# Mixture-of-experts phase: gathers interleaved with the gate projection, output gate applied before the scatter, and normalisation of the second token tile moved to the scalar engine

A Trainium2 kernel in raw Bass, reviewed for correctness before it was run.

## The reference

~~~python
import math
import jax, jax.numpy as jnp
from jax import lax
import numpy as np
D_MODEL = 2048
BATCH = 1
SEQ = 256
DEPTH = 1
D_MIX = D_MODEL
D_DIFF = D_MIX // 2
D_HGRN = D_MIX - D_DIFF
DIFF_HEAD_DIM = 128
DIFF_QK_DIM = DIFF_HEAD_DIM // 2
N_DIFF_HEADS = D_DIFF // DIFF_HEAD_DIM
HGRN_HEAD_DIM = 128
N_HGRN_HEADS = D_HGRN // HGRN_HEAD_DIM
HGRN_CHUNK = 64
Q_BLOCK = 128
NUM_BUCKETS = 32
MAX_DISTANCE = 128
N_EXPERTS = 16
N_GROUPS = 4
EXPERTS_PER_GROUP = N_EXPERTS // N_GROUPS
TOP_K = 2
D_EXPERT = D_MODEL // 4
N_MOD = 6
EPS = 1e-6
IN_COLS = 3 * D_DIFF + 4 * D_HGRN
SPLITS = [D_DIFF, 2 * D_DIFF, 3 * D_DIFF, 3 * D_DIFF + D_HGRN, 3 * D_DIFF + 2 * D_HGRN, 3 * D_DIFF + 3 * D_HGRN]
kernel_name = "hybrid_diffattn_hgrn2_groupedmoe_adaln"
def rms_norm(x, g):
    xf = x.astype(jnp.float32)
    y = xf * lax.rsqrt(jnp.mean(xf * xf, axis=-1, keepdims=True) + EPS)
    return (y * g.astype(jnp.float32)).astype(x.dtype)
def t5_bucket(n):
    max_exact = NUM_BUCKETS // 2
    nf = jnp.maximum(n, 1).astype(jnp.float32)
    large = max_exact + (jnp.log(nf / max_exact) / math.log(MAX_DISTANCE / max_exact)
                         * (NUM_BUCKETS - max_exact)).astype(jnp.int32)
    large = jnp.minimum(large, NUM_BUCKETS - 1)
    return jnp.where(n < max_exact, n, large)
def diff_attention(q, k, v, rel_table, lam, lambda_init, subln_g):
    B, S = q.shape[0], q.shape[1]
    nb = S // Q_BLOCK
    H2 = 2 * N_DIFF_HEADS
    qf = q.astype(jnp.float32) * (DIFF_QK_DIM ** -0.5)
    kf = k.astype(jnp.float32)
    vf = v.astype(jnp.float32)
    lam = lam.astype(jnp.float32)
    q_blocks = qf.reshape(B, nb, Q_BLOCK, H2, DIFF_QK_DIM).transpose(1, 0, 2, 3, 4)
    kpos = jnp.arange(S)
    def one_block(args):
        qb, blk = args
        qpos = blk * Q_BLOCK + jnp.arange(Q_BLOCK)
        rel = qpos[:, None] - kpos[None, :]
        causal = rel >= 0
        bias = rel_table.astype(jnp.float32)[t5_bucket(jnp.maximum(rel, 0))]
        s = jnp.einsum('bqhd,bkhd->bhqk', qb, kf) + bias.transpose(2, 0, 1)[None]
        s = jnp.where(causal[None, None], s, -1e30)
        p = jax.nn.softmax(s, axis=-1).reshape(B, N_DIFF_HEADS, 2, Q_BLOCK, S)
        a = p[:, :, 0] - lam * p[:, :, 1]
        return jnp.einsum('bhqk,bkhd->bqhd', a, vf)
    o = lax.map(one_block, (q_blocks, jnp.arange(nb)))
    o = o.transpose(1, 0, 2, 3, 4).reshape(B, S, N_DIFF_HEADS, DIFF_HEAD_DIM)
    o = rms_norm(o, subln_g) * (1.0 - lambda_init)
    return o.reshape(B, S, D_DIFF)
def hgrn2(q, f_raw, v, g, lb, norm_g):
    B, S, _ = q.shape
    H, dk, C = N_HGRN_HEADS, HGRN_HEAD_DIM, HGRN_CHUNK
    nc = S // C
    lbf = lb.astype(jnp.float32)
    fr = f_raw.astype(jnp.float32)
    f = lbf + (1.0 - lbf) * jax.nn.sigmoid(fr)
    log_f = jnp.log(jnp.maximum(f, jnp.finfo(jnp.float32).tiny))
    k = (1.0 - lbf) * jax.nn.sigmoid(-fr)
    def chunks(t):
        return t.astype(jnp.float32).reshape(B, nc, C, H, dk).transpose(1, 0, 3, 2, 4)
    xs = (chunks(q), chunks(k), chunks(v), chunks(log_f))
    causal = jnp.tril(jnp.ones((C, C), dtype=bool))[:, :, None]
    def step(state, inp):
        qc, kc, vc, lc = inp
        b = jnp.cumsum(lc, axis=2)
        b_end = b[:, :, -1:, :]
        o_inter = jnp.einsum('bhtd,bhdv->bhtv', qc * jnp.exp(b), state)
        rel = b[:, :, :, None, :] - b[:, :, None, :, :]
        decay = jnp.where(causal, jnp.exp(jnp.minimum(rel, 0.0)), 0.0)
        scores = jnp.einsum('bhtd,bhsd,bhtsd->bhts', qc, kc, decay)
        o_intra = jnp.einsum('bhts,bhsv->bhtv', scores, vc)
        new_state = (jnp.exp(b_end[:, :, 0, :])[..., None] * state
                     + jnp.einsum('bhsd,bhsv->bhdv', kc * jnp.exp(b_end - b), vc))
        return new_state, o_inter + o_intra
    state0 = jnp.zeros((B, H, dk, dk), jnp.float32)
    _, o = lax.scan(step, state0, xs)
    o = o.transpose(1, 0, 3, 2, 4).reshape(B, S, H, dk)
    o = rms_norm(o, norm_g).reshape(B, S, D_HGRN)
    return o * jax.nn.silu(g.astype(jnp.float32))
def grouped_moe(h, w_router, b_router, w_gate, w_up, w_down):
    B, S, D = h.shape
    t = h.reshape(B * S, D)
    logits = (t @ w_router).astype(jnp.float32) + b_router.astype(jnp.float32)
    probs = jax.nn.softmax(logits, axis=-1)
    grouped = probs.reshape(-1, N_GROUPS, EXPERTS_PER_GROUP)
    group_score = lax.top_k(grouped, TOP_K)[0].sum(-1)
    group_sel = jnp.argmax(group_score, axis=-1)
    expert_mask = jnp.repeat(jax.nn.one_hot(group_sel, N_GROUPS, dtype=jnp.bool_), EXPERTS_PER_GROUP, axis=-1)
    masked = jnp.where(expert_mask, probs, -1.0)
    top_vals, top_idx = lax.top_k(masked, TOP_K)
    weights = top_vals / jnp.sum(top_vals, axis=-1, keepdims=True)
    gates = jnp.sum(jax.nn.one_hot(top_idx, N_EXPERTS, dtype=jnp.float32) * weights[..., None], axis=-2)
    hg = jnp.einsum('td,edf->tef', t, w_gate)
    hu = jnp.einsum('td,edf->tef', t, w_up)
    act = jax.nn.silu(hg) * hu * gates[..., None].astype(hg.dtype)
    y = jnp.einsum('tef,efd->td', act, w_down)
    return y.reshape(B, S, D)
def setup_inputs(seed: int = 0) -> dict:
    key = jax.random.key(seed)
    ks = jax.random.split(key, 24)
    f32 = jnp.float32
    nrm = lambda k, shape, s: jax.random.normal(k, shape, f32) * s
    return {
        "x": nrm(ks[0], (BATCH, SEQ, D_MODEL), 1.0),
        "c": nrm(ks[1], (BATCH, D_MODEL), 1.0),
        "w_in": nrm(ks[2], (DEPTH, D_MODEL, IN_COLS), D_MODEL ** -0.5),
        "w_out": nrm(ks[3], (DEPTH, D_MIX, D_MODEL), D_MIX ** -0.5),
        "attn_norm": 1.0 + nrm(ks[4], (DEPTH, D_MODEL), 0.02),
        "ffn_norm": 1.0 + nrm(ks[5], (DEPTH, D_MODEL), 0.02),
        "w_ada": nrm(ks[6], (DEPTH, D_MODEL, N_MOD * D_MODEL), 0.2 * D_MODEL ** -0.5),
        "b_ada": nrm(ks[7], (DEPTH, N_MOD * D_MODEL), 0.02),
        "lambda_q1": nrm(ks[8], (DEPTH, DIFF_QK_DIM), 0.1),
        "lambda_k1": nrm(ks[9], (DEPTH, DIFF_QK_DIM), 0.1),
        "lambda_q2": nrm(ks[10], (DEPTH, DIFF_QK_DIM), 0.1),
        "lambda_k2": nrm(ks[11], (DEPTH, DIFF_QK_DIM), 0.1),
        "diff_subln": 1.0 + nrm(ks[12], (DEPTH, DIFF_HEAD_DIM), 0.02),
        "hgrn_lb": 1.0 + nrm(ks[13], (DEPTH, D_HGRN), 0.1),
        "hgrn_norm": 1.0 + nrm(ks[14], (DEPTH, HGRN_HEAD_DIM), 0.02),
        "rel_bias": nrm(ks[15], (NUM_BUCKETS, 2 * N_DIFF_HEADS), 0.5),
        "w_router": nrm(ks[16], (D_MODEL, N_EXPERTS), D_MODEL ** -0.5),
        "b_router": nrm(ks[17], (N_EXPERTS,), 0.01),
        "w_gate": nrm(ks[18], (DEPTH, N_EXPERTS, D_MODEL, D_EXPERT), D_MODEL ** -0.5),
        "w_up": nrm(ks[19], (DEPTH, N_EXPERTS, D_MODEL, D_EXPERT), D_MODEL ** -0.5),
        "w_down": nrm(ks[20], (DEPTH, N_EXPERTS, D_EXPERT, D_MODEL), D_EXPERT ** -0.5),
        "final_norm": 1.0 + nrm(ks[21], (D_MODEL,), 0.02),
    }
def reference(x, c, w_in, w_out, attn_norm, ffn_norm, w_ada, b_ada, lambda_q1, lambda_k1, lambda_q2, lambda_k2,
              diff_subln, hgrn_lb, hgrn_norm, rel_bias, w_router, b_router, w_gate, w_up, w_down, final_norm):
    B, S, _ = x.shape
    lb_soft = jax.nn.softmax(hgrn_lb.astype(jnp.float32), axis=0)
    lower_bounds = jnp.maximum(jnp.cumsum(lb_soft, axis=0) - lb_soft[0:1], 0.0)
    c_act = jax.nn.silu(c)
    for l in range(DEPTH):
        mod = c_act @ w_ada[l] + b_ada[l]
        shift1, scale1, gate1, shift2, scale2, gate2 = jnp.split(mod, N_MOD, axis=-1)
        h = rms_norm(x, attn_norm[l]) * (1.0 + scale1[:, None]) + shift1[:, None]
        proj = h @ w_in[l]
        qd, kd, vd, qh, fh, ih, gh = jnp.split(proj, SPLITS, axis=-1)
        lambda_init = 0.8 - 0.6 * math.exp(-0.3 * l)
        lam = (jnp.exp(jnp.sum(lambda_q1[l].astype(jnp.float32) * lambda_k1[l].astype(jnp.float32)))
               - jnp.exp(jnp.sum(lambda_q2[l].astype(jnp.float32) * lambda_k2[l].astype(jnp.float32)))
               + lambda_init)
        attn_out = diff_attention(qd.reshape(B, S, 2 * N_DIFF_HEADS, DIFF_QK_DIM),
                                  kd.reshape(B, S, 2 * N_DIFF_HEADS, DIFF_QK_DIM),
                                  vd.reshape(B, S, N_DIFF_HEADS, DIFF_HEAD_DIM),
                                  rel_bias, lam, lambda_init, diff_subln[l])
        hgrn_out = hgrn2(qh, fh, ih, gh, lower_bounds[l], hgrn_norm[l])
        mixed = jnp.concatenate([attn_out.astype(h.dtype), hgrn_out.astype(h.dtype)], axis=-1) @ w_out[l]
        x = x + gate1[:, None] * mixed
        h2 = rms_norm(x, ffn_norm[l]) * (1.0 + scale2[:, None]) + shift2[:, None]
        x = x + gate2[:, None] * grouped_moe(h2, w_router, b_router, w_gate[l], w_up[l], w_down[l])
    return rms_norm(x, final_norm)
_drawn_inputs = setup_inputs
def setup_inputs(seed=0):
    import zlib
    import numpy as np
    out = dict(_drawn_inputs(seed))
    spreads = {}
    factors = {'attn_norm': 8.0,
     'ffn_norm': 4.635,
     'lambda_q1': 5.792,
     'lambda_k1': 8.0,
     'lambda_q2': 8.0,
     'lambda_k2': 3.996,
     'diff_subln': 8.0,
     'hgrn_norm': 8.0,
     'b_router': 8.0,
     'final_norm': 2.761}
    for name, (base, spread) in spreads.items():
        noise = np.random.default_rng([zlib.crc32(name.encode()), seed]).standard_normal(out[name].shape)
        drawn = base * np.exp(spread * noise) if base else spread * noise
        out[name] = __import__('jax').numpy.asarray(drawn.astype(out[name].dtype))
    for name, factor in factors.items():
        out[name] = (out[name] * factor).astype(out[name].dtype)
    return out
~~~

## The kernel before

This version passed the check below.

Parts that the change does not touch are left out, as marked.

~~~python
import math
from contextlib import ExitStack
import numpy as np
import concourse.bass as bass
from concourse import mybir
F32 = mybir.dt.float32
I32 = mybir.dt.int32
U8 = mybir.dt.uint8
ALU = mybir.AluOpType
ACT = mybir.ActivationFunctionType
AX = mybir.AxisListType.X
P = 128
D = 2048
SEQ = 256
NT = SEQ // P
KT = D // P
PANEL = 512
NP_D = D // PANEL
HD = 128
D_DIFF = D // 2
D_HGRN = D - D_DIFF
NH = D_DIFF // HD
GH = PANEL // HD
NG = NH // GH
QK = HD // 2
CHUNK = 64
BUCKETS = 32
MAX_DISTANCE = 128
NE = 16
NGRP = 4
EPG = NE // NGRP
DE = D // 4
FT = DE // P
CAP = P // 2
NPAIR = NE // 2
ROUNDS = SEQ // CAP
EPS = 1e-6
LAMBDA_INIT = 0.8 - 0.6 * math.exp(-0.3 * 0)
CLAMP = 87.0
SPLIT = 2.0 ** -63
TINY = float(np.finfo(np.float32).tiny)
BIAS_W = 3 * P
COL_QD, COL_KD, COL_VD = 0, D_DIFF, 2 * D_DIFF
COL_QH = 3 * D_DIFF
COL_FH, COL_IH, COL_GH = COL_QH + D_HGRN, COL_QH + 2 * D_HGRN, COL_QH + 3 * D_HGRN
LEVELS = [0, 32, 16, 8, 4, 2, 1, 64]
PER_HGRN, PER_DIFF, PER_EXPERTS = 27 + 4 * 14, 24 + 3 * 14, 11
ROW_C, ROW_AN, ROW_FN, ROW_LB, ROW_SUB, ROW_HN, N_ROWS = 0, 16, 32, 48, 56, 57, 58
def shape_constants():
    n = np.arange(P)
    ident = np.eye(P, dtype=np.float32)
    before = (n[:, None] < n[None, :]).astype(np.float32)
    slot = np.broadcast_to(np.tile(np.arange(CAP), 2)[None, :], (P, P)).astype(np.float32)
    rank = np.broadcast_to(np.concatenate([NE - np.arange(NE), NGRP - np.arange(NGRP)])[None, :], (P, NE + NGRP))
    consts = np.concatenate([ident, before, slot, rank.astype(np.float32)], axis=1)
    masks = []
    for half in LEVELS:
        if half == 0:
            m = n[:, None] == n[None, :]
# ... lines 60 to 73 left out
class Chain:
    def __init__(self, eng, sem):
        self.eng, self.sem, self.n, self.turns = eng, sem, 0, 0
    def step(self, ins):
        ins.then_inc(self.sem, 1)
        self.n += 1
    def wait(self):
        self.eng.wait_ge(self.sem, self.turns + self.n)
    def link(self, ins):
        self.step(ins)
        self.wait()
    def enter(self, i, per):
        self.before, self.per, self.outer = self.n, per, self.turns
# ... lines 87 to 91 left out
def build_program(nc, x, c, w_in, w_out, attn_norm, ffn_norm, w_ada, b_ada, lambda_q1, lambda_k1, lambda_q2,
                  lambda_k2, diff_subln, hgrn_lb, hgrn_norm, rel_bias, w_router, b_router, w_gate, w_up, w_down,
                  final_norm, consts, masks, onehot, out):
    with ExitStack() as ctx:
        def sb(name, shape, dt=F32):
            return ctx.enter_context(nc.sbuf_tensor(name, shape, dt))
        def sem(name):
            return ctx.enter_context(nc.semaphore(name))
        SLOT = 8 * PANEL
# ... lines 101 to 153 left out
        tmp = work[:, 4608:5120]
        arow = [sb("arow", [P, PANEL])[:, :], work[:, 6656:7168]]
        xn = mixT[:, :, :].rearrange("p k t -> p (k t)").rearrange("p (m n) -> p m n", m=NT)
        xn2 = hT[:, :, :].rearrange("p k t -> p (k t)").rearrange("p (m n) -> p m n", m=NT)
        h2T = mixT
        xe = work[:, 0:2048].rearrange("p (k s) -> p k s", k=KT)
        ys = work[:, 2048:4096]
        sel = work[:, 4096:4352].rearrange("p (m s) -> p m s", m=NT)
        selg = work[:, 4352:4608].rearrange("p (m s) -> p m s", m=NT)
        selT = work[:, 4608:4864]
        hid = work[:, 4864:5376]
        hidT = work[:, 5376:5888].rearrange("p (f s) -> p f s", f=FT)
        ytmp = work[:, 5888:6400]
        fnorm = gates_bc[:, 0:D]
        wr = work[:, 0:KT * 32].rearrange("p (k e) -> p k e", k=KT)
        lt = work[:, KT * 32:KT * 32 + SEQ]
        rt = work[:, 1024:1536]
        def rview(n, w):
            return rt[:, n:n + w]
        logit = rview(0, 32).rearrange("p (m e) -> p m e", m=NT)
        prob = rview(64, 32).rearrange("p (m e) -> p m e", m=NT)
        pair1 = rview(96, 48).rearrange("p (g q) -> p g q", q=6)
        gsc = rview(144, 8)
        gtmp = rview(152, 8)
        msk4 = rview(160, 8)
# ... lines 179 to 185 left out
        bias_rows = nc.dram_tensor("bias_rows", (2 * NH, BIAS_W), F32, kind="Internal")
        bank = [ctx.enter_context(nc.psum_tensor(f"bank{b}", [P, PANEL], F32)) for b in range(8)]
# ... lines 188 to 227 left out
        wout_done, wout_read = sem("w_out_bank_done"), sem("w_out_bank_read")
        res_ready = sem("residual_chunk_ready")
        wr_loaded = sem("router_loaded")
        rt_pe, rt_act, rt_dve = sem("router_pe"), sem("router_act"), sem("router_dve")
        chosen_ready = sem("experts_chosen")
        routed = sem("routed")
        m_full = [sem(f"gather{b}_full") for b in range(2)]
        m_read = [sem(f"gather{b}_read") for b in range(2)]
        sel_ready = sem("selection_ready")
        gate_done, up_done = sem("gate_done"), sem("up_done")
        gate_clamped, gate_exp = sem("gate_clamped"), sem("gate_exp")
        hid_ready = sem("hidden_ready")
        y_done, y_act, y_dve = sem("down_done"), sem("down_copied_act"), sem("down_copied_vec")
        sc_done, sc_read = sem("scatter_done"), sem("scatter_read")
        fn_loaded = sem("final_norm_loaded")
        moe_out = sem("moe_out")
        out_ready, out_saved = sem("out_ready"), sem("out_saved")
        c_dve, c_pool, c_rounds = sem("vector_steps"), sem("gpsimd_steps"), sem("vector_round_steps")
        block = ctx.enter_context(nc.Block())
        ADA0 = 4
        WIN_G, WIN_A = 3 * GH + NT, 2 * GH + NT
        WIN_ALL = NG * (WIN_G + WIN_A)
        AUX_G = 8
        AUX_A = AUX_G + 6 * NG
        AUX_O = AUX_A + 9 * NG
        HX_G = [11, 10]
        HX_A = 6
# ... lines 255 to 257 left out
        GIVEN = 1
# ... lines 259 to 261 left out
        def _(sp):
            for signal in given:
                sp.sem_inc(signal, GIVEN)
            for m in range(NT):
                sp.dma_start(res[:, m, :], x[m * P:(m + 1) * P, :]).then_inc(s_x, 16)
            small = lambda dst, src: sp.dma_start(dst, src).then_inc(s_small, 16)
            for n, v in enumerate((lambda_q1, lambda_q2, lambda_k1, lambda_k2)):
# ... lines 269 to 273 left out
            def load(w, s, half, col, row=None):
                sp.dma_start(panelv(s), w_rows(w, (half if row is None else row) * 8 * P, col)).then_inc(full[s], 16)
            with sp.Fori(0, ADA0) as i:
                for pair, done in ((0, ada_a), (1, ada_b)):
                    col = (2 * i + pair) * PANEL
                    sp.wait_ge(free[2 * pair], GIVEN + i)
                    load(w_ada, 2 * pair, 0, col)
                    sp.wait_ge(done, GIVEN + i)
                    load(w_ada, 2 * pair + 1, 1, col)
            with sp.Fori(0, NG) as i:
# ... lines 284 to 291 left out
            for n, col in enumerate((2 * D, 5 * D)):
                sp.dma_start(gates_bc[:, n * D:(n + 1) * D], b_ada[0:1, col:col + D].to_broadcast([P, D])).then_inc(s_bload, 16)
            with sp.Fori(0, NG) as j:
                for t, (wcol, nbanks) in enumerate(((COL_QD, 0), (COL_KD, GH), (COL_VD, 2 * GH))):
# ... lines 296 to 317 left out
            def expert_loads(n, e, first):
# ... lines 319 to 331 left out
                for k, (w, q, s, released, value) in enumerate(plan):
# ... lines 333 to 336 left out
                    for a in range(2):
                        if w is None:
                            sp.dma_start(dsd(s, a), kdn(q, a)).then_inc(efull[s], 16)
                        else:
                            sp.dma_start(dst(s, a), kin(w, q, a)).then_inc(efull[s], 16)
            n_slot0 = ADA0 + 7 * NG + 3
            expert_loads(0, 0, True)
# ... lines 344 to 351 left out
            for m in range(NT):
                for a, at in enumerate((slice(0, D // 2), slice(D // 2, D))):
                    sp.wait_ge(out_ready, 2 * m + a + 1)
                    sp.dma_start(out[m * P:(m + 1) * P, at], res[:, m, at]).then_inc(out_saved, 16)
            sp.wait_ge(out_saved, 16 * 2 * NT)
        @block.gpsimd
# ... lines 358 to 418 left out
        def _(pe):
# ... lines 420 to 534 left out
            with pe.Fori(0, NG) as i:
# ... lines 536 to 542 left out
                def outputs(h):
# ... lines 544 to 550 left out
                    mm(o[:, P:SEQ], vv[:, 0, :], sc_off[:, h * P:(h + 1) * P], stop=False)
                    mm(o[:, P:SEQ], vv[:, 1, :], sc_diag[:, h * SEQ + P:(h + 1) * SEQ], start=False).then_inc(hx_full[b], 1)
                levels = [lambda lv=lv: level(i, lv) for lv in range(8)]
                beside = [[], [nop, lambda: turn_ada(0, u0)],
# ... lines 555 to 565 left out
            def scores(j, h):
                for s in range(2):
                    pe.wait_ge(hx_read[s], GIVEN + hx_base[s] + HX_A * j + h)
                for s in range(2):
                    r = slice(s * QK, (s + 1) * QK)
                    q, k = heads(qd)[r, h, :], heads(kd)[r, h, :]
                    mm(hx[s][:, 0:SEQ], q[:, P:SEQ], k)
                    mm(hx[s][:, SEQ:SEQ + P], q[:, 0:P], k[:, 0:P]).then_inc(hx_full[s], 1)
            def probs_T(j, h, use):
                pe.wait_ge(a_ready, GH * j + h + 1)
# ... lines 576 to 579 left out
            with pe.Fori(0, NG) as j:
# ... lines 581 to 600 left out
                for h in range(GH):
# ... lines 602 to 607 left out
                    mm(o[:, P:SEQ], vv[:, 0, :], aT[:, h, P:2 * P], stop=False)
                    mm(o[:, P:SEQ], vv[:, 1, :], aT[:, h, 2 * P:3 * P], start=False).then_inc(hx_full[b], 1)
                norm_sums([hx_base[b] + HX_A * j + 4 for b in range(2)], a0 + 7, osq_d)
            def out_project(n, s, filled, read):
                pe.wait_ge(win_read, GIVEN + WIN_ALL)
                pe.wait_ge(wout_read, read)
                for half in range(2):
                    pe.wait_ge(full[s + half], filled)
                    if half:
                        pe.wait_ge(diff_out, GIVEN + NG)
# ... lines 618 to 636 left out
            out_project(3, 2, 16 * (used + 3), 4)
            pe.wait_ge(xn_ready, 2 * NT)
            pe.wait_ge(aux_read, GIVEN + AUX_O + 2)
            pe.wait_ge(wout_read, 8)
# ... lines 641 to 653 left out
            for m in range(NT):
                ins = pe.transpose(bank[1][:, m * P:(m + 1) * P], lt[:, m * P:(m + 1) * P], ident)
            ins.then_inc(rt_pe, 1)
            pe.wait_ge(chosen_ready, 1)
            mm(bank[2][:, 0:NE], before, chosen[:, 0, :])
            mm(bank[2][:, NE:2 * NE], ones[:, :], chosen[:, 0, :], stop=False)
            mm(bank[2][:, NE:2 * NE], before, chosen[:, 1, :], start=False)
            mm(bank[2][:, 2 * NE:3 * NE], ones[:, :], chosen[:, 0, :], stop=False)
            mm(bank[2][:, 2 * NE:3 * NE], ones[:, :], chosen[:, 1, :], start=False).then_inc(rt_pe, 1)
            def experts(n, r):
                half = [slice(0, CAP), slice(CAP, P)]
                pe.wait_ge(sel_ready, n + r + 1)
                for j in range(4):
                    b = j % 2
                    pe.wait_ge(m_read[b], GIVEN + 3 * n + j // 2)
                    for kk in range(4):
                        k = 4 * j + kk
                        for m in range(NT):
                            ins = mm(hx[b][:, kk * P:(kk + 1) * P], xn2[:, m, k * P:(k + 1) * P], sel[:, m, :],
                                     start=m == 0, stop=m == NT - 1)
                    ins.then_inc(m_full[b], 1)
                pe.wait_ge(m_read[0], GIVEN + 3 * n + 2)
                for m in range(NT):
                    ins = pe.transpose(hx[0][:, m * P:(m + 1) * P], selg[:, m, :], ident)
                ins.then_inc(m_full[0], 1)
                for o, slots, fills, done in ((acc, (0, 1, 2, 3), (1, 1, 1, 1), gate_done), (aux, (4, 5, 6, 1), (1, 1, 1, 2), up_done)):
                    pe.wait_ge(hid_ready, GIVEN + n)
                    for q, (s, f) in enumerate(zip(slots, fills)):
                        pe.wait_ge(efull[s], 32 * (n + 1 if s in (0, 6) else 2 * n + f))
                        if o is acc:
                            pe.wait_ge(m_read[q % 2], GIVEN + 3 * n + q // 2 + 1)
                        wp = slotv(s).rearrange("p (e k n) -> p e k n", e=2, k=4)
                        for kk in range(4):
                            k = 4 * q + kk
                            for e in range(2):
                                ins = mm(o[half[e], :], xe[:, k, half[e]], wp[:, e, kk, :], start=k == 0, stop=k == KT - 1)
                        ins.then_inc(done if q == 3 else efree[s], 1)
                pe.wait_ge(hid_ready, GIVEN + n + 1)
                pe.wait_ge(m_read[1], GIVEN + 3 * n + 2)
                for f in range(FT):
                    ins = pe.transpose(hx[1][:, f * P:(f + 1) * P], hid[:, f * P:(f + 1) * P], ident)
                ins.then_inc(m_full[1], 1)
                pe.wait_ge(m_read[1], GIVEN + 3 * n + 3)
                pe.wait_ge(sc_read, GIVEN + 8 * n)
                for f, s in enumerate((2, 3, 4, 5)):
                    pe.wait_ge(efull[s], 32 * (2 * n + 2))
                    wp = ring[:, s, :].rearrange("p (e n) -> p e n", e=2)
                    for dc in range(NP_D):
                        for e in range(2):
                            ins = mm(pw[dc][half[e], :], hidT[:, f, half[e]], wp[:, e, dc * PANEL:(dc + 1) * PANEL],
                                     start=f == 0, stop=f == FT - 1)
                        if f == FT - 1:
                            ins.then_inc(y_done, 1)
                    if f < FT - 1:
                        ins.then_inc(efree[s], 1)
                pe.wait_ge(m_read[0], GIVEN + 3 * n + 3)
                pe.wait_ge(y_act, 2 * n + 2)
                pe.wait_ge(y_dve, 2 * n + 2)
                for m in range(NT):
                    for dc in range(NP_D):
                        if m:
                            pe.wait_ge(sc_read, GIVEN + 8 * n + dc + 1)
                        mm(pw[dc][:, :], selT[:, m * P:(m + 1) * P], ys[:, dc * PANEL:(dc + 1) * PANEL]).then_inc(sc_done, 1)
            with pe.Fori(0, NPAIR) as i:
                experts(i, 0)
            pe.wait_ge(routed, 1)
            most = pe.value_load(count_i[0:1, 0:1], min_val=0, max_val=SEQ)
            with pe.If(most > CAP):
                with pe.Fori(1, ROUNDS) as r:
                    with pe.Fori(0, NPAIR) as i:
                        experts(r * NPAIR + i, r)
        @block.scalar
        def _(act):
# ... lines 727 to 738 left out
            for m in range(NT):
                act.activation(xn[:, m, :], res[:, m, :], ACT.Square, accum_out=stat[:, m:m + 1]).then_inc(sumsq, 1)
            act.wait_ge(pre_t, 1)
            act.activation(cols[:, :], aux[:, 0:N_ROWS], ACT.Copy).then_inc(pre_v, 1)
            act.wait_ge(pre_v, 1)
            act.activation(stat[:, 24:24 + KT], cols[:, ROW_C:ROW_C + KT], ACT.Exp, scale=-1.0).then_inc(pre_v, 1)
            act.wait_ge(pre_t, 2)
            act.activation(bcols[:, :], acc[:, 0:64], ACT.Copy).then_inc(pre_v, 1)
            act.wait_ge(pre_t, 3)
            act.activation(work[0:2 * NH, 6656:6656 + BIAS_W], hx[1][0:2 * NH, 0:BIAS_W], ACT.Copy).then_inc(brow_ready, 1)
            act.wait_ge(pre_d, 1)
            act.activation(lams[0:1, 2:4], lams[0:1, 0:2], ACT.Exp).then_inc(pre_v, 1)
            act.wait_ge(pre_d, 2)
            act.activation(lb[:, 1, :], lb[:, 0, :], ACT.Exp).then_inc(pre_v, 1)
            act.wait_ge(pre_t, 4)
            act.activation(stat[:, 4:5], hx[0][:, 0:1], ACT.Copy, scale=-1.0).then_inc(pre_v, 1)
            for q in range(0, KT // 2, 2):
                act.wait_ge(xt_full, q + 1)
                act.activation(hT[:, 2 * q:2 * q + 2, :].rearrange("p k t -> p (k t)"), pw[q % 4][:, :], ACT.Copy).then_inc(xt_a, 1)
            def copy_row(done, value):
                act.wait_ge(done, GIVEN + value)
                act.activation(arow[0], acc[:, :], ACT.Copy).then_inc(ada_copied, 1)
            with act.Fori(0, ADA0) as i:
                copy_row(ada_a, i + 1)
# ... lines 763 to 770 left out
            def copy_banks(w0, dst):
                for b in range(GH):
                    act.wait_ge(win_done, GIVEN + w0 + b + 1)
                    act.activation(dst[:, b * SEQ:(b + 1) * SEQ], pw[b][:, 0:SEQ], ACT.Copy).then_inc(win_read, 1)
            def copy_queries(w0, dst):
                for b in range(GH):
                    act.wait_ge(win_done, GIVEN + w0 + b + 1)
                    act.activation(dst[:, b * SEQ:(b + 1) * SEQ].rearrange("p (c n) -> p c n", n=P),
                                   backwards(pw[b][:, 0:SEQ]), ACT.Copy, scale=float(QK) ** -0.5).then_inc(win_read, 1)
            def copy_values(w0, dst):
                for m in range(NT):
                    act.wait_ge(win_done, GIVEN + w0 + m + 1)
                    act.activation(toks(dst)[:, m, :], pw[m][:, :], ACT.Copy).then_inc(win_read, 1)
            def head_outputs(used, dst, square):
                for h in range(GH):
# ... lines 786 to 788 left out
                    act.activation(dst[:, at], hx[b][:, 0:SEQ], ACT.Copy)
                    act.activation(square[:, at], hx[b][:, 0:SEQ], ACT.Square).then_inc(hx_read[b], 1)
            def rstd(read, n, src, dst):
                act.wait_ge(aux_read, GIVEN + read)
                act.activation(dst, src, ACT.Ln).then_inc(or_log, 1)
                act.wait_ge(or_log, n + 1)
                act.activation(dst, dst, ACT.Exp, scale=-0.5).then_inc(or_ready, 1)
            with act.Fori(0, NG) as i:
                w0 = WIN_G * i
                act.wait_ge(hgrn_out, GIVEN + i)
                copy_banks(w0, dbuf[0])
                act.wait_ge(f_clamped, i + 1)
                act.activation(zbuf[0], dbuf[1], ACT.Exp, scale=-1.0).then_inc(f_exp, 1)
                act.wait_ge(f_split, i + 1)
                act.activation(zbuf[0], dbuf[1], ACT.Ln).then_inc(f_log, 1)
                act.activation(zbuf[1], dbuf[0], ACT.Ln, scale=1.0 / SPLIT).then_inc(f_log, 1)
                copy_banks(w0 + GH, qh)
                for lv, n in enumerate(LEVELS[1:] + [P]):
# ... lines 807 to 823 left out
                act.wait_ge(g_clamped, i + 1)
                act.activation(zbuf[1], zbuf[1], ACT.Exp, scale=-1.0).then_inc(g_exp, 1)
                rstd(AUX_G + 6 * i + 5, i, dbuf[0], dbuf[1])
            act.wait_ge(hgrn_out, GIVEN + NG)
            with act.Fori(0, NG) as j:
# ... lines 829 to 833 left out
                def probs_forward(h):
                    act.wait_ge(aux_full, a0 + 4 + h)
                    act.activation(aT[:, h, :].rearrange("p (c n) -> p c n", n=P), backwards(aux[:, 0:3 * P]),
                                   ACT.Copy).then_inc(aux_read, 1)
                for h in range(GH):
                    act.wait_ge(max_ready, GH * j + h + 1)
# ... lines 840 to 848 left out
                copy_values(w0 + 2 * GH, vd)
                act.wait_ge(a_ready, GH * j + GH)
                head_outputs([hx_base[b] + HX_A * j + 4 for b in range(2)], odb, osq_d)
                rstd(a0 + 9, NG + j, rs_d, rs_d)
            act.wait_ge(diff_out, GIVEN + NG)
            act.wait_ge(wr_zeroed, 1)
            act.dma_start(wr[:, :, 0:NE], w_router.rearrange("(k p) e -> p k e", p=P)).then_inc(wr_loaded, 16)
            for q in range(NT * NP_D):
                n, m = q // NT, q % NT
                act.wait_ge(res_ready, q + 1)
                act.activation(ring[:, 4, q * PANEL:(q + 1) * PANEL], res[:, m, n * PANEL:(n + 1) * PANEL], ACT.Square,
                               accum_out=stat[:, 52 + m * NP_D + n:53 + m * NP_D + n]).then_inc(sumsq, 1)
            for q in range(0, KT // 2, 2):
                act.wait_ge(xt_full, KT // 2 + q + 1)
                for k in (2 * q, 2 * q + 1):
                    ins = act.activation(h2T[:, k, :], bank[q][:, (k % 2) * SEQ:(k % 2 + 1) * SEQ], ACT.Identity,
                                         scale=a_mul[:, KT + k:KT + k + 1], bias=mod[:, 2 * KT + k:2 * KT + k + 1])
                ins.then_inc(xt_a, 1)
            act.wait_ge(wout_read, NT * NP_D)
            act.dma_start(fnorm, final_norm.rearrange("(o d) -> o d", o=1).to_broadcast([P, D])).then_inc(fn_loaded, 16)
            act.wait_ge(rt_pe, 1)
            act.activation(lt, bank[0][:, 0:SEQ], ACT.Copy).then_inc(rt_act, 1)
            act.wait_ge(rt_dve, 1)
            act.activation(prob, prob, ACT.Exp).then_inc(rt_act, 1)
            def experts(n):
                for j in (0, 2):
                    act.wait_ge(m_full[0], 3 * n + j // 2 + 1)
                    for kk in range(4):
                        k = 4 * j + kk
                        ins = act.activation(xe[:, k, :], hx[0][:, kk * P:(kk + 1) * P], ACT.Identity,
                                             scale=a_mul[:, KT + k:KT + k + 1], bias=mod[:, 2 * KT + k:2 * KT + k + 1])
                    ins.then_inc(m_read[0], 1)
                act.wait_ge(m_full[0], 3 * n + 3)
                act.activation(selT, hx[0][:, 0:SEQ], ACT.Copy).then_inc(m_read[0], 1)
                act.wait_ge(gate_clamped, n + 1)
                act.activation(hid, hid, ACT.Exp, scale=-1.0).then_inc(gate_exp, 1)
                act.wait_ge(m_full[1], 3 * n + 3)
                act.activation(hidT[:, :, :], hx[1][:, :].rearrange("p (f s) -> p f s", f=FT), ACT.Copy).then_inc(m_read[1], 1)
                for dc in range(2):
                    act.wait_ge(y_done, 4 * n + dc + 1)
                    act.activation(ys[:, dc * PANEL:(dc + 1) * PANEL], pw[dc][:, :], ACT.Copy).then_inc(y_act, 1)
            with act.Fori(0, NPAIR) as i:
                experts(i)
            act.wait_ge(routed, 1)
            most = act.value_load(count_i[0:1, 0:1], min_val=0, max_val=SEQ)
            with act.If(most > CAP):
                with act.Fori(1, ROUNDS) as r:
                    with act.Fori(0, NPAIR) as i:
                        experts(r * NPAIR + i)
            act.wait_ge(moe_out, 1)
            for m in range(NT):
                act.activation(xn2[:, m, :], res[:, m, :], ACT.Square, accum_out=stat[:, m:m + 1]).then_inc(sumsq, 1)
        @block.vector
        def _(dve):
# ... lines 903 to 914 left out
            dve.wait_ge(sumsq, NT)
            ts(stat[:, 2:4], stat[:, 0:2], 1.0 / D, EPS, ALU.mult, ALU.add).then_inc(var_ready, 1)
            dve.wait_ge(s_small, 16 * 17)
            dve.tensor_copy(msk[:, :, :].rearrange("p l n -> p (l n)"), work[:, 0:len(LEVELS) * P]).then_inc(mask_ready, 1)
            ch.link(tt(lam[0:1, 0:2, :], lam[0:1, 0:2, :], lam[0:1, 2:4, :], ALU.mult))
            dve.reduce_sum(lams[0:1, 0:2], lam[0:1, 0:2, :], axis=AX).then_inc(pre_d, 1)
            dve.wait_ge(rstd_ready, 1)
            for m in range(NT):
                ts(xn[:, m, :], res[:, m, :], stat[:, 2 + m:3 + m], None, ALU.mult).then_inc(xn_ready, 1)
            dve.wait_ge(pre_v, 1)
            lbc = cols[:, ROW_LB:ROW_LB + NH]
# ... lines 926 to 940 left out
            for q in range(1, KT // 2, 2):
                dve.wait_ge(xt_full, q + 1)
                dve.tensor_copy(hT[:, 2 * q:2 * q + 2, :].rearrange("p k t -> p (k t)"), pw[q % 4][:, :]).then_inc(xt_v, 1)
            def sum_columns(use, col):
                dve.wait_ge(aux_full, use + 1)
# ... lines 946 to 982 left out
            with dve.Fori(0, NG) as i:
# ... lines 984 to 994 left out
                for h in range(GH):
# ... lines 996 to 998 left out
                    ch.step(ts(dbuf[0][:, at], zbuf[1][:, at], lb[:, 0, bass.ds(hd, 1)], lb[:, 4, bass.ds(hd, 1)], ALU.mult, ALU.add))
                ch.wait()
                ts(dbuf[1], dbuf[0], SPLIT, None, ALU.max)
                ts(dbuf[0], dbuf[0], TINY, SPLIT, ALU.max, ALU.min).then_inc(f_split, 1)
# ... lines 1003 to 1014 left out
                def keep(level):
                    for b in range(2):
                        dve.wait_ge(hx_full[b], HX_G[b] * i + level + 1)
                        dst = sc_diag[:, b * 4 * P:(b + 1) * 4 * P].rearrange("p (q n) -> p q n", n=P)
                        ch.step(dve.memset(waiter[:, 2 * level + b:2 * level + b + 1], 0.0))
                        own = msk[:, level:level + 1, :].to_broadcast([P, 4, P])
                        dve.copy_predicated(dst, own, hx[b][:, :].rearrange("p (q n) -> p q n", n=P)).then_inc(hx_read[b], 1)
                halves = LEVELS[1:] + [P]
                dve.wait_ge(mask_ready, 1)
# ... lines 1024 to 1034 left out
                dve.wait_ge(hx_full[0], HX_G[0] * i + 9)
                dve.tensor_copy(sc_off, hx[0][:, :]).then_inc(hx_read[0], 1)
                sum_columns(u0 + 2, 2 * KT + 16 * i + 8)
                sum_panel(n0 + 3, 1, u0 + 2)
                for q in range(2):
                    dve.wait_ge(aux_full, u0 + 4 + q)
                    ts(dbuf[0][:, q * PANEL:(q + 1) * PANEL], aux[:, :], EPS, None, ALU.add).then_inc(aux_read, 1)
                dve.wait_ge(win_read, GIVEN + w0 + WIN_G)
                ts(zbuf[1], gh, -CLAMP, None, ALU.max).then_inc(g_clamped, 1)
# ... lines 1044 to 1055 left out
            def add_gate(use, col):
                dve.wait_ge(aux_full, use + 1)
                g = gates_bc[:, bass.ds(col, PANEL)]
                tt(g, aux[:, :], g, ALU.add).then_inc(aux_read, 1)
            with dve.Fori(0, NG) as j:
                ch.enter(j, PER_DIFF)
# ... lines 1062 to 1068 left out
                def biased(h):
# ... lines 1070 to 1073 left out
                    for s in range(2):
                        dve.wait_ge(hx_full[s], hx_base[s] + HX_A * j + h + 1)
                        tt(sbuf[:, b, s, :], hx[s][:, 0:3 * P], bias[:, b, s, :], ALU.add).then_inc(hx_read[s], 1)
                    for s in range(2):
                        dve.wait_ge(hx_read[s], GIVEN + hx_base[s] + HX_A * j + h + 1)
# ... lines 1079 to 1081 left out
                def mixed(h):
# ... lines 1083 to 1088 left out
                    for q, (at, n) in enumerate(((0, SEQ), (SEQ, P))):
                        ch.step(ts(amix[:, at:at + n], sbuf[:, b, 1, at:at + n], hstat[:, b, 5 + 2 * q:6 + 2 * q], None, ALU.mult))
                    ch.wait()
                    for q, (at, n) in enumerate(((0, SEQ), (SEQ, P))):
                        ins = stt(amix[:, at:at + n], sbuf[:, b, 0, at:at + n], hstat[:, b, 4 + 2 * q:5 + 2 * q],
# ... lines 1094 to 1101 left out
                for q in range(2):
                    dve.wait_ge(aux_full, a0 + 8 + q)
                    ts(rs_d[:, q * PANEL:(q + 1) * PANEL], aux[:, :], EPS, None, ALU.add).then_inc(aux_read, 1)
                dve.wait_ge(or_ready, NG + j + 1)
                for b in range(2):
# ... lines 1107 to 1115 left out
            for q in range(NT * NP_D):
# ... lines 1117 to 1119 left out
                if q:
                    dve.wait_ge(res_ready, q)
                tt(tmp, pw[2 * (n % 2) + m][:, :], gates_bc[:, at], ALU.mult).then_inc(wout_read, 1)
                dve.wait_ge(wout_read, q + 1)
                tt(res[:, m, at], res[:, m, at], tmp, ALU.add).then_inc(res_ready, 1)
                if q in (1, 3):
                    add_gate(AUX_O + q // 2, (6 + q // 2) * PANEL)
            dve.wait_ge(sumsq, NT + NT * NP_D)
            ch.link(dve.reduce_sum(stat[:, 0:2], stat[:, 52:60].rearrange("p (m n) -> p m n", m=NT), axis=AX))
            ts(stat[:, 2:4], stat[:, 0:2], 1.0 / D, EPS, ALU.mult, ALU.add).then_inc(var_ready, 1)
            dve.wait_ge(rstd_ready, 2)
            dve.wait_ge(res_ready, NT * NP_D)
            for m in range(NT):
                ts(xn2[:, m, :], res[:, m, :], stat[:, 2 + m:3 + m], None, ALU.mult).then_inc(xn_ready, 1)
            for q in range(1, KT // 2, 2):
                dve.wait_ge(xt_full, KT // 2 + q + 1)
                for k in (2 * q, 2 * q + 1):
                    ins = ts(h2T[:, k, :], bank[q][:, (k % 2) * SEQ:(k % 2 + 1) * SEQ], a_mul[:, KT + k:KT + k + 1],
                             mod[:, 2 * KT + k:2 * KT + k + 1], ALU.mult, ALU.add)
                ins.then_inc(xt_v, 1)
            spread = lambda v, w: v.rearrange("p (m o) -> p m o", o=1).to_broadcast([P, v.shape[1], w])
            m2 = rview(352, 2)
            v1, v2, rs = rview(354, 2), rview(356, 2), rview(358, 2)
            gm = rview(360, 2)
            dve.wait_ge(rt_pe, 2)
            br = stat[:, 8:8 + NE].rearrange("p (o e) -> p o e", o=1).to_broadcast([P, NT, NE])
# ... lines 1146 to 1191 left out
            ch.link(tt(pos[:, :, 0:NE], masked, t16, ALU.add))
            dve.tensor_copy(count_i[0:1, 0:1], stat[0:1, 5:6]).then_inc(routed, 1)
            def select(e):
                for m in range(NT):
# ... lines 1196 to 1201 left out
            def experts(n, e, ch):
                for j in (1, 3):
                    dve.wait_ge(m_full[1], 3 * n + j // 2 + 1)
                    for kk in range(4):
                        k = 4 * j + kk
                        ins = ts(xe[:, k, :], hx[1][:, kk * P:(kk + 1) * P], a_mul[:, KT + k:KT + k + 1],
                                 mod[:, 2 * KT + k:2 * KT + k + 1], ALU.mult, ALU.add)
                    ins.then_inc(m_read[1], 1)
                dve.wait_ge(gate_done, n + 1)
                ts(hid, acc[:, :], -CLAMP, None, ALU.max).then_inc(gate_clamped, 1)
                dve.wait_ge(gate_exp, n + 1)
                ch.link(ts(hid, hid, 1.0, None, ALU.add))
                ch.link(dve.reciprocal(hid, hid))
                ch.link(tt(hid, acc[:, :], hid, ALU.mult))
                dve.wait_ge(up_done, n + 1)
                tt(hid, aux[:, :], hid, ALU.mult).then_inc(hid_ready, 1)
                dve.wait_ge(m_full[0], 3 * n + 3)
                select(e + 2)
                for dc in range(2, NP_D):
                    dve.wait_ge(y_done, 4 * n + dc + 1)
                    dve.tensor_copy(ys[:, dc * PANEL:(dc + 1) * PANEL], pw[dc][:, :]).then_inc(y_dve, 1)
                for q in range(NT * NP_D):
                    m, dc = q // NP_D, q % NP_D
                    at = slice(dc * PANEL, (dc + 1) * PANEL)
                    dve.wait_ge(sc_done, 8 * n + q + 1)
                    ch.wait()
                    tt(ytmp, pw[dc][:, :], gates_bc[:, D + dc * PANEL:D + (dc + 1) * PANEL], ALU.mult).then_inc(sc_read, 1)
                    dve.wait_ge(sc_read, GIVEN + 8 * n + q + 1)
                    ch.step(tt(res[:, m, at], res[:, m, at], ytmp, ALU.add))
            ch.wait()
            select(0)
            with dve.Fori(0, NPAIR) as i:
                ch.enter(i, PER_EXPERTS)
                experts(i, 2 * i, ch)
                ch.leave(NPAIR)
            dve.wait_ge(routed, 1)
            most = dve.value_load(count_i[0:1, 0:1], min_val=0, max_val=SEQ)
            ch.wait()
            with dve.If(most > CAP):
                with dve.Fori(1, ROUNDS) as r:
                    rounds = Chain(dve, c_rounds)
                    rounds.turns = (r - 1) * (1 + NPAIR * PER_EXPERTS)
                    rounds.link(ts(pos[:, :, :], pos[:, :, :], -float(CAP), None, ALU.add))
                    select(0)
                    with dve.Fori(0, NPAIR) as i:
                        rounds.enter(i, PER_EXPERTS)
                        experts(r * NPAIR + i, 2 * i, rounds)
                        rounds.leave(NPAIR)
                    rounds.wait()
            dve.nop().then_inc(moe_out, 1)
            dve.wait_ge(sumsq, 2 * NT + NT * NP_D)
            ts(stat[:, 2:4], stat[:, 0:2], 1.0 / D, EPS, ALU.mult, ALU.add).then_inc(var_ready, 1)
            dve.wait_ge(rstd_ready, 3)
            dve.wait_ge(fn_loaded, 16)
            for m in range(NT):
                for at in (slice(0, D // 2), slice(D // 2, D)):
                    stt(res[:, m, at], res[:, m, at], stat[:, 2 + m:3 + m], fnorm[:, at], ALU.mult, ALU.mult).then_inc(out_ready, 1)
_INS = ["x", "c", "w_in", "w_out", "attn_norm", "ffn_norm", "w_ada", "b_ada", "lambda_q1", "lambda_k1", "lambda_q2",
        "lambda_k2", "diff_subln", "hgrn_lb", "hgrn_norm", "rel_bias", "w_router", "b_router", "w_gate", "w_up",
        "w_down", "final_norm"]
def kernel(**inputs):
    import numpy as _np
# ... lines 1264 to 1269 left out
    for name, a in [(n, _np.ascontiguousarray(inputs[n])) for n in _INS] + list(consts.items()):
        arrays[f"in_{name}"] = a
        args[name] = nc.dram_tensor(f"in_{name}", a.shape, _mybir.dt.from_np(a.dtype), kind="ExternalInput").ap()
    for name in ("x", "w_in", "w_out", "w_ada", "w_gate", "w_up", "w_down"):
        args[name] = args[name][0]
    out = nc.dram_tensor("out_y", (1, SEQ, D), F32, kind="ExternalOutput").ap()
# ... lines 1276 to 1279 left out
~~~

## The change

The rewrite shortens the expert loop. The tensor engine interleaves the later gathers with the gate projection instead of finishing all four first. The vector engine multiplies each expert output by the residual gate while evacuating it from PSUM, so each scatter result needs one add into `res` and the `ytmp` buffer goes away. The scalar engine scales the second token tile of the normalised residual while the vector engine scales the first.

~~~diff
--- before.py
+++ after.py
@@ -43,9 +43,9 @@
 COL_QD, COL_KD, COL_VD = 0, D_DIFF, 2 * D_DIFF
 COL_QH = 3 * D_DIFF
 COL_FH, COL_IH, COL_GH = COL_QH + D_HGRN, COL_QH + 2 * D_HGRN, COL_QH + 3 * D_HGRN
 LEVELS = [0, 32, 16, 8, 4, 2, 1, 64]
-PER_HGRN, PER_DIFF, PER_EXPERTS = 27 + 4 * 14, 24 + 3 * 14, 11
+PER_HGRN, PER_DIFF, PER_EXPERTS = 27 + 4 * 14, 24 + 3 * 14, 3
 ROW_C, ROW_AN, ROW_FN, ROW_LB, ROW_SUB, ROW_HN, N_ROWS = 0, 16, 32, 48, 56, 57, 58
 def shape_constants():
     n = np.arange(P)
     ident = np.eye(P, dtype=np.float32)
@@ -162,9 +162,8 @@
         selg = work[:, 4352:4608].rearrange("p (m s) -> p m s", m=NT)
         selT = work[:, 4608:4864]
         hid = work[:, 4864:5376]
         hidT = work[:, 5376:5888].rearrange("p (f s) -> p f s", f=FT)
-        ytmp = work[:, 5888:6400]
         fnorm = gates_bc[:, 0:D]
         wr = work[:, 0:KT * 32].rearrange("p (k e) -> p k e", k=KT)
         lt = work[:, KT * 32:KT * 32 + SEQ]
         rt = work[:, 1024:1536]
@@ -236,9 +235,9 @@
         sel_ready = sem("selection_ready")
         gate_done, up_done = sem("gate_done"), sem("up_done")
         gate_clamped, gate_exp = sem("gate_clamped"), sem("gate_exp")
         hid_ready = sem("hidden_ready")
-        y_done, y_act, y_dve = sem("down_done"), sem("down_copied_act"), sem("down_copied_vec")
+        y_done, y_gated = sem("down_done"), sem("down_gated")
         sc_done, sc_read = sem("scatter_done"), sem("scatter_read")
         fn_loaded = sem("final_norm_loaded")
         moe_out = sem("moe_out")
         out_ready, out_saved = sem("out_ready"), sem("out_saved")
@@ -662,33 +661,42 @@
             mm(bank[2][:, 2 * NE:3 * NE], ones[:, :], chosen[:, 1, :], start=False).then_inc(rt_pe, 1)
             def experts(n, r):
                 half = [slice(0, CAP), slice(CAP, P)]
                 pe.wait_ge(sel_ready, n + r + 1)
-                for j in range(4):
+                def gather(j):
                     b = j % 2
                     pe.wait_ge(m_read[b], GIVEN + 3 * n + j // 2)
                     for kk in range(4):
                         k = 4 * j + kk
                         for m in range(NT):
                             ins = mm(hx[b][:, kk * P:(kk + 1) * P], xn2[:, m, k * P:(k + 1) * P], sel[:, m, :],
                                      start=m == 0, stop=m == NT - 1)
                     ins.then_inc(m_full[b], 1)
-                pe.wait_ge(m_read[0], GIVEN + 3 * n + 2)
-                for m in range(NT):
-                    ins = pe.transpose(hx[0][:, m * P:(m + 1) * P], selg[:, m, :], ident)
-                ins.then_inc(m_full[0], 1)
-                for o, slots, fills, done in ((acc, (0, 1, 2, 3), (1, 1, 1, 1), gate_done), (aux, (4, 5, 6, 1), (1, 1, 1, 2), up_done)):
-                    pe.wait_ge(hid_ready, GIVEN + n)
-                    for q, (s, f) in enumerate(zip(slots, fills)):
-                        pe.wait_ge(efull[s], 32 * (n + 1 if s in (0, 6) else 2 * n + f))
-                        if o is acc:
-                            pe.wait_ge(m_read[q % 2], GIVEN + 3 * n + q // 2 + 1)
-                        wp = slotv(s).rearrange("p (e k n) -> p e k n", e=2, k=4)
-                        for kk in range(4):
-                            k = 4 * q + kk
-                            for e in range(2):
-                                ins = mm(o[half[e], :], xe[:, k, half[e]], wp[:, e, kk, :], start=k == 0, stop=k == KT - 1)
-                        ins.then_inc(done if q == 3 else efree[s], 1)
+                def gathered_gates():
+                    pe.wait_ge(m_read[0], GIVEN + 3 * n + 2)
+                    for m in range(NT):
+                        ins = pe.transpose(hx[0][:, m * P:(m + 1) * P], selg[:, m, :], ident)
+                    ins.then_inc(m_full[0], 1)
+                def expert_part(o, q, s, filled, done):
+                    pe.wait_ge(efull[s], filled)
+                    wp = slotv(s).rearrange("p (e k n) -> p e k n", e=2, k=4)
+                    for kk in range(4):
+                        k = 4 * q + kk
+                        for e in range(2):
+                            ins = mm(o[half[e], :], xe[:, k, half[e]], wp[:, e, kk, :], start=k == 0, stop=k == KT - 1)
+                    ins.then_inc(done if q == 3 else efree[s], 1)
+                gather(0)
+                gather(1)
+                pe.wait_ge(hid_ready, GIVEN + n)
+                for q in range(4):
+                    pe.wait_ge(m_read[q % 2], GIVEN + 3 * n + q // 2 + 1)
+                    expert_part(acc, q, q, 32 * (2 * n + 1 if q else n + 1), gate_done)
+                    if q < 2:
+                        gather(q + 2)
+                    elif q == 2:
+                        gathered_gates()
+                for q, (s, filled) in enumerate(((4, 32 * (2 * n + 1)), (5, 32 * (2 * n + 1)), (6, 32 * (n + 1)), (1, 32 * (2 * n + 2)))):
+                    expert_part(aux, q, s, filled, up_done)
                 pe.wait_ge(hid_ready, GIVEN + n + 1)
                 pe.wait_ge(m_read[1], GIVEN + 3 * n + 2)
                 for f in range(FT):
                     ins = pe.transpose(hx[1][:, f * P:(f + 1) * P], hid[:, f * P:(f + 1) * P], ident)
@@ -706,10 +714,9 @@
                             ins.then_inc(y_done, 1)
                     if f < FT - 1:
                         ins.then_inc(efree[s], 1)
                 pe.wait_ge(m_read[0], GIVEN + 3 * n + 3)
-                pe.wait_ge(y_act, 2 * n + 2)
-                pe.wait_ge(y_dve, 2 * n + 2)
+                pe.wait_ge(y_gated, NP_D * n + NP_D)
                 for m in range(NT):
                     for dc in range(NP_D):
                         if m:
                             pe.wait_ge(sc_read, GIVEN + 8 * n + dc + 1)
@@ -857,8 +864,10 @@
                 n, m = q // NT, q % NT
                 act.wait_ge(res_ready, q + 1)
                 act.activation(ring[:, 4, q * PANEL:(q + 1) * PANEL], res[:, m, n * PANEL:(n + 1) * PANEL], ACT.Square,
                                accum_out=stat[:, 52 + m * NP_D + n:53 + m * NP_D + n]).then_inc(sumsq, 1)
+            act.wait_ge(rstd_ready, 2)
+            act.activation(xn2[:, 1, :], res[:, 1, :], ACT.Copy, scale=stat[:, 3:4]).then_inc(xn_ready, 1)
             for q in range(0, KT // 2, 2):
                 act.wait_ge(xt_full, KT // 2 + q + 1)
                 for k in (2 * q, 2 * q + 1):
                     ins = act.activation(h2T[:, k, :], bank[q][:, (k % 2) * SEQ:(k % 2 + 1) * SEQ], ACT.Identity,
@@ -883,11 +892,8 @@
                 act.wait_ge(gate_clamped, n + 1)
                 act.activation(hid, hid, ACT.Exp, scale=-1.0).then_inc(gate_exp, 1)
                 act.wait_ge(m_full[1], 3 * n + 3)
                 act.activation(hidT[:, :, :], hx[1][:, :].rearrange("p (f s) -> p f s", f=FT), ACT.Copy).then_inc(m_read[1], 1)
-                for dc in range(2):
-                    act.wait_ge(y_done, 4 * n + dc + 1)
-                    act.activation(ys[:, dc * PANEL:(dc + 1) * PANEL], pw[dc][:, :], ACT.Copy).then_inc(y_act, 1)
             with act.Fori(0, NPAIR) as i:
                 experts(i)
             act.wait_ge(routed, 1)
             most = act.value_load(count_i[0:1, 0:1], min_val=0, max_val=SEQ)
@@ -1128,10 +1134,9 @@
             ch.link(dve.reduce_sum(stat[:, 0:2], stat[:, 52:60].rearrange("p (m n) -> p m n", m=NT), axis=AX))
             ts(stat[:, 2:4], stat[:, 0:2], 1.0 / D, EPS, ALU.mult, ALU.add).then_inc(var_ready, 1)
             dve.wait_ge(rstd_ready, 2)
             dve.wait_ge(res_ready, NT * NP_D)
-            for m in range(NT):
-                ts(xn2[:, m, :], res[:, m, :], stat[:, 2 + m:3 + m], None, ALU.mult).then_inc(xn_ready, 1)
+            ts(xn2[:, 0, :], res[:, 0, :], stat[:, 2:3], None, ALU.mult).then_inc(xn_ready, 1)
             for q in range(1, KT // 2, 2):
                 dve.wait_ge(xt_full, KT // 2 + q + 1)
                 for k in (2 * q, 2 * q + 1):
                     ins = ts(h2T[:, k, :], bank[q][:, (k % 2) * SEQ:(k % 2 + 1) * SEQ], a_mul[:, KT + k:KT + k + 1],
@@ -1216,19 +1221,18 @@
                 dve.wait_ge(up_done, n + 1)
                 tt(hid, aux[:, :], hid, ALU.mult).then_inc(hid_ready, 1)
                 dve.wait_ge(m_full[0], 3 * n + 3)
                 select(e + 2)
-                for dc in range(2, NP_D):
-                    dve.wait_ge(y_done, 4 * n + dc + 1)
-                    dve.tensor_copy(ys[:, dc * PANEL:(dc + 1) * PANEL], pw[dc][:, :]).then_inc(y_dve, 1)
+                for dc in range(NP_D):
+                    dve.wait_ge(y_done, NP_D * n + dc + 1)
+                    tt(ys[:, dc * PANEL:(dc + 1) * PANEL], pw[dc][:, :], gates_bc[:, D + dc * PANEL:D + (dc + 1) * PANEL],
+                       ALU.mult).then_inc(y_gated, 1)
+                dve.wait_ge(sc_read, GIVEN + 8 * n)
                 for q in range(NT * NP_D):
                     m, dc = q // NP_D, q % NP_D
                     at = slice(dc * PANEL, (dc + 1) * PANEL)
                     dve.wait_ge(sc_done, 8 * n + q + 1)
-                    ch.wait()
-                    tt(ytmp, pw[dc][:, :], gates_bc[:, D + dc * PANEL:D + (dc + 1) * PANEL], ALU.mult).then_inc(sc_read, 1)
-                    dve.wait_ge(sc_read, GIVEN + 8 * n + q + 1)
-                    ch.step(tt(res[:, m, at], res[:, m, at], ytmp, ALU.add))
+                    tt(res[:, m, at], pw[dc][:, :], res[:, m, at], ALU.add).then_inc(sc_read, 1)
             ch.wait()
             select(0)
             with dve.Fori(0, NPAIR) as i:
                 ch.enter(i, PER_EXPERTS)
@@ -1236,8 +1240,9 @@
                 ch.leave(NPAIR)
             dve.wait_ge(routed, 1)
             most = dve.value_load(count_i[0:1, 0:1], min_val=0, max_val=SEQ)
             ch.wait()
+            dve.wait_ge(sc_read, GIVEN + 8 * NPAIR)
             with dve.If(most > CAP):
                 with dve.Fori(1, ROUNDS) as r:
                     rounds = Chain(dve, c_rounds)
                     rounds.turns = (r - 1) * (1 + NPAIR * PER_EXPERTS)
@@ -1247,8 +1252,9 @@
                         rounds.enter(i, PER_EXPERTS)
                         experts(r * NPAIR + i, 2 * i, rounds)
                         rounds.leave(NPAIR)
                     rounds.wait()
+                    dve.wait_ge(sc_read, r * (8 * NPAIR) + (GIVEN + 8 * NPAIR))
             dve.nop().then_inc(moe_out, 1)
             dve.wait_ge(sumsq, 2 * NT + NT * NP_D)
             ts(stat[:, 2:4], stat[:, 0:2], 1.0 / D, EPS, ALU.mult, ALU.add).then_inc(var_ready, 1)
             dve.wait_ge(rstd_ready, 3)
~~~

## The check

The check is the build for the chip, then a run in the instruction-level simulator with its race detector on. The run must end, and the outputs must be finite and agree with the reference within bounds. The ways it can end:

A. it passes
B. a data race: two accesses to the same memory (SBUF, PSUM or DRAM) that nothing orders, a PSUM bank conflict among them
C. a semaphore race: a wait that different increments can meet, or an increment or clear that is not ordered with a wait and can change what the wait sees
D. deadlock or hang: instructions wait on each other for ever, whether the build finds the cycle, the simulator stops, or the run times out
E. NaN or inf turns up in an output or on the way
F. wrong values: finite, but they differ from the reference by more than the check allows
G. a read of memory that was never written or still holds another tile's data, or an access out of bounds
H. the build refuses the kernel: no space, an operand or instruction that the hardware rules do not allow, or a check of the builder such as low-precision accumulation
I. the chip stops the program with an error

## The review, before the run

**Gather banks `hx[0]`, `hx[1]`.**
- `m_full[0]` is raised by gather 0, gather 2 and the gate transpose. `m_full[1]` is raised by gather 1, gather 3 and the hidden transpose. That is three each per trip, in the same order as before.
- `gather(2)` waits for `m_read[0]` at `GIVEN + 3n + 1`, after the scalar engine has emptied gather 0. `gather(3)` does the same on `m_read[1]`. Safe.
- Projection part q waits for `m_read[q % 2]` at `GIVEN + 3n + q//2 + 1`: 3n+1, 3n+1, 3n+2, 3n+2. Each wait covers the `xe` columns that part reads.

**`sel`, `selg`.** The vector engine overwrites both in `select(e + 2)` after `m_full[0]` reaches `3n + 3`. `gathered_gates()` follows q = 2 and `gather(3)` follows q = 1. The third increment therefore still implies that all four gathers have finished.

**`acc`, `aux`.** The single `pe.wait_ge(hid_ready, GIVEN + n)` now stands before both projections. `hid_ready` is raised by the last read of `aux`, which comes after the reads of `acc`. The open accumulation in `acc` is interleaved only with matmuls and transposes into other banks.

**Weight slots.** Old thresholds were `n+1` for slots 0 and 6, and `2n+f` otherwise. New ones are n+1, 2n+1, 2n+1, 2n+1 for slots 0–3, then 2n+1, 2n+1, n+1, 2n+2 for slots 4, 5, 6, 1. They are identical, and the order of `efree`, `gate_done` and `up_done` is unchanged. The interleaving needs loads earlier relative to gathers 2 and 3, but slot consumption order is the same, so no cycle appears.

**`ys` and `pw`.**
- The vector engine reads `pw[dc]` after `y_done` 4n+dc+1 and raises `y_gated` four times per trip. The tensor engine waits for 4n+4 before it scatters over the same banks.
- The second scatter pass waits for `sc_read` 8n+dc+1, and the next down projection waits for 8n+8.
- `ys` is rewritten only after all eight `sc_done` of the previous trip.
- The gate varies only along columns, so multiplying before the scatter matmul is algebraically the same.

**`res`.**
- The eight adds of a trip touch eight distinct regions, so they need no chain between them.
- The previous trip's writes are ordered by `dve.wait_ge(sc_read, GIVEN + 8 * n)`. `sc_read` now sits on the add itself, so reaching that value means the writes have finished.
- After the loop the wait is 1 + 64. After round r it is 64r + 65, which matches 8·(8r + 8) + 1. So `moe_out` on a `nop` cannot overtake the adds.

**Chain counts.** The eight `ch.step` adds are gone and three links remain, so `PER_EXPERTS` = 3. The old 11 was 3 + 8, so `select` takes no steps. `rounds.turns` uses 1 + 8·3 per round, which matches.

**`xn2` on two engines.**
- The scalar engine has passed `res_ready` 8 in its square loop and waits for `rstd_ready` 2 before reading `stat[:, 3:4]`. Its own visible stream produces no `rstd_ready`, so it does not wait on itself.
- The earlier readers of `hT` are ordered through the vector engine's chain behind `rstd_ready`.
- Later writes to `res` follow `sc_done`, which follows the tensor engine's wait on `xn_ready`.

**Least trusted place: `xn_ready`.** It now takes one unordered increment from each of two engines. The total is 2 + 1 + 1 = 4, and the wait is `2 * NT` = 4, the final value. The wait cannot pass without both, so no subset is ambiguous. Waits at 1 or 2 in the first phase would be long past by then.

**Legality.** The new `Copy` takes a `[P, 1]` fp32 scale. The Trainium skill's ScalarE page allows scale as a per-partition pointer operand. The final add takes one PSUM and one SBUF input, and only one PSUM input is allowed. A leftover use of `ytmp`, `y_act` or `y_dve` in omitted lines would break the build. All visible uses are gone, and the old waits on the two semaphores carried no `GIVEN`, so they would not be in that list.

**Numerics.** Everything stays fp32; only the rounding order of the gate multiply changes.

Chances: A 87%, B 4%, C 3%, D 2%, E 0.5%, F 1%, G 0.5%, H 1.5%, I 0.5%

Forecast: A

## The result

The version passed the check.

## Why

The pass fits what the visible lines order.

**Interleaved gathers.** The scalar and vector engines still empty the gathers in their old order. `gather(2)` and `gather(3)` wait on `pe.wait_ge(m_read[b], GIVEN + 3 * n + j // 2)`, so each bank has been emptied before it is filled again. Gate part q waits for `GIVEN + 3 * n + q // 2 + 1` on `m_read[q % 2]`, which covers the `xe` columns it reads. While part 0 or 1 runs, the other engines write `xe` columns of a different k. Waiting one lower for a part would let the tensor engine read stale columns.

No wait cycle arises. Of the gathers, parts 0 and 1 need only 0 and 1, and the engines that empty those gathers have nothing to await between them and gathers 2 and 3.

**Selection buffers.** `select(e + 2)` follows `dve.wait_ge(m_full[0], 3 * n + 3)`. `gathered_gates()` raises the third count after `gather(3)` in code order, so all four gathers have read `sel` by then. The vector engine has by then also waited for gather 3 itself, on `m_full[1]` at 3n + 2, and for `up_done`, so `sel` does not depend on the place of this call alone.

**Scalar engine running ahead.** It no longer waits on `y_done`. Its next writes to `xe`, `selT` and `hidT` each wait for an `m_full` count. The tensor engine raises that count only after its reads of the previous trip.

**Gate before scatter.** `ys` rows are expert slots, while the old product was on token rows. The swap is right only because the gate row is the same on every partition. `b_ada` is loaded with `to_broadcast([P, D])`, and the old version already needed equal rows for all tokens. The scatter waits for `y_gated` at `NP_D * n + NP_D`, that is 4n + 4, matching four increments per trip.

**The residual add.** The old code ordered the final adds with `ch.wait()`. The adds are no longer chain steps, so the new waits replace that order:
- After the loop, `dve.wait_ge(sc_read, GIVEN + 8 * NPAIR)` is 65, which is 1 plus 8 pairs of 8 adds.
- After round r, `r * (8 * NPAIR) + (GIVEN + 8 * NPAIR)` is 64r + 65.

Without them, `dve.nop().then_inc(moe_out, 1)` could release the scalar engine's squares of `res` while adds were still in flight. Between trips the order also follows through the tensor engine, which waits for `sc_read` before the down projection that raises `y_done`.

**Chain length.** The links left are the add, the reciprocal and the multiply, so 3 is right. A stale 11 would make the counts of later trips disagree with the increments.

**Split normalisation.** `xn_ready` gets 2 + 1 + 1 = 4, and the wait is for the final value, so the unordered pair cannot satisfy it early.

**Not settled.** Nothing shows whether `most > CAP` held, so the round loop may not have run. The bindings of `hx`, `acc`, `aux` and `pw` to banks, and the bodies of `enter`, `leave` and `select`, are left out in whole or in part. No speed is shown.

## On a chip

No chip run is shown. The Trainium skill's PSUM page says a sequencer-only `nop` does not wait for earlier engine work to complete, so on a chip `moe_out` relies on the two `sc_read` waits in front of it. The same page makes two engines in one bank and quadrant at the same time an error, so the bank bindings in the left-out lines also matter there.

## The review in hindsight

The forecast was right. The deciding step was to follow what the removed chain steps used to order: it checked `sc_read` at 1 + 64 after the loop and 64r + 65 after each round, and concluded that "`moe_out` on a `nop` cannot overtake the adds". It also recovered `PER_EXPERTS` = 3 from 11 = 3 + 8, which shows that `select` takes no steps although most of its body is left out.

Two places were thin. It did not trace the scalar engine, which lost its `y_done` waits and can now run ahead; the `m_full` waits before `xe`, `selT` and `hidT` close that. It also said the earlier readers of `hT` "are ordered through the vector engine's chain behind `rstd_ready`" without quoting a line. A shorter argument lies in the scalar engine's own `act.wait_ge(res_ready, q + 1)` up to 8: those adds use output-projection results, which `out_project` computes after `pe.wait_ge(win_read, GIVEN + WIN_ALL)`. The input projections, which should be the last readers of `hT`, stand in left-out lines.

Its proof of the gate swap, that the gate varies only along columns, was right: rows changed from tokens to slots, so equal rows on all partitions are needed.

## What to carry to other kernels

When steps leave a chained counter, list everything that chain's waits ordered and find the new wait that covers each item, above all before a signal on a `nop`. Recount the per-trip constant and every multiple of it. When a wait is deleted from an engine, trace how far that engine can now run ahead and which wait stops its next write to each shared buffer. When a multiply moves across a matmul, check that its operand is still right for what the partitions now hold.
